# Two-layer transformer with gated delta, sliding-window and memory attention, gated FFN

A Trainium2 kernel in Tile, and a series of changes to it. Each change is traced through the code, then its result is given.

The kernel keeps the residual as eight tiles `self.x` of 128 features by 512 tokens and runs two layers over them, each a mixing stage followed by a gated FFN. The projection matmuls take operands split into a high and a low part (`split`, `mm3`) and accumulate in PSUM tiles drawn from tagged slots by `bank`; VectorE and ScalarE evacuate them. Squares of `self.x` are summed in `self.acc`, from which `rstd_from` builds the norm factor that is applied after the projections. In layer 1 the attention steps of earlier heads are placed between the matmuls of later projections through `between`. The framework derives the data dependencies and slot waits from tile accesses, and `use` and `fn` add edges that keep activations behind the right table load.

## The inputs

The reference program's inputs, by name, type and shape:

~~~text
x: float32 [1, 512, 1024]
mem: float32 [1, 256, 1024]
positions: int32 [1, 512]
ln_mix: float32 [2, 1024]
ln_ffn: float32 [2, 1024]
ln_mem: float32 [1024]
w_mem_kv: float32 [2, 1024, 512]
w_out: float32 [2, 1024, 1024]
w_gate_up: float32 [2, 1024, 5632]
w_down: float32 [2, 2816, 1024]
gdn_w_in: float32 [1, 1024, 3340]
gdn_conv: float32 [1, 4, 2304]
gdn_A_log: float32 [1, 6]
gdn_dt_bias: float32 [1, 6]
gdn_norm: float32 [1, 128]
swa_w_q: float32 [1, 1024, 1024]
swa_sinks: float32 [1, 12]
ln_kv: float32 [1024]
w_kv: float32 [1024, 256]
ln_final: float32 [1024]
~~~

## The kernel

This version passes the check below. Parts that the changes do not touch are left out, as marked.

~~~python
import math
from contextlib import ExitStack, contextmanager
import numpy as np
import concourse.bass as bass
import concourse.tile as tile
from concourse import mybir
F32 = mybir.dt.float32
F32R = mybir.dt.float32r
I32 = mybir.dt.int32
AF = mybir.ActivationFunctionType
ALU = mybir.AluOpType
AX = mybir.AxisListType
PSUM = bass.MemoryType.PSUM
DRAM = bass.MemoryType.DRAM
P = 128
T = 512
D = 1024
KD = D // P
H = 6
NC = 4
NH = H * NC
ML = 256
DFF = 2816
FT = DFF // P
EPS = 1e-6
LINE = 64
SHIFT, SPARE = 52, 64
NEG = -1e30
BASE = 32
NB = P // BASE
LN_EXP = "natural_log_exp_and_others"
SILU_SIN = "silu_and_others"
G_MIX, G_FFN, G_MEM, G_KV, G_FIN = (0, 8), (16, 24), 32, 40, 48
G_CONV = 56
G_GDN = G_CONV + 18 * 4
G_N = G_GDN + 1
C_ID, C_U, C_CAUS, C_BAND = 0, 128, 256, 384
C_SEL, C_INV, C_SIGN = 640, 652, 653
C_N = 654
INV_FREQ = [float.fromhex(s) for s in (
    "0x1.0000000000000p+0", "0x1.8d275e0000000p-3", "0x1.3411900000000p-5", "0x1.ddee9c0000000p-8",
    "0x1.72ba440000000p-10", "0x1.1f91f00000000p-12", "0x1.be21880000000p-15", "0x1.5a0f4e0000000p-17")]
SHUFFLE = list(range(8, 16)) + list(range(8)) + list(range(16, 32))
def _pieces(value, bits, n):
    out = []
    for _ in range(n - 1):
        q = 2.0 ** (math.floor(math.log2(abs(value))) - bits + 1)
        p = math.floor(value / q) * q
        out.append(p)
        value -= p
    out.append(float(np.float32(value)))
    return out
# ... lines 53 to 69 left out
class Builder:
    def __init__(self, tc, a):
        self.tc, self.nc, self.a = tc, tc.nc, a
        self.n = 0
        self.table, self.table_ins, self.table_users = None, None, []
    def t(self, pool, shape, dtype=F32, tag=None, bufs=None, name=None):
        self.n += 1
        nm = f"{name or tag}_{self.n}"
        kw = {}
        if tag is not None:
            kw["tag"] = tag
        if bufs is not None:
            kw["bufs"] = bufs
        width = LINE // mybir.dt.size(dtype)
        n = math.prod(shape[1:])
        if pool.space not in (PSUM, DRAM) and n % width:
            flat = pool.tile([shape[0], -(-n // width) * width], dtype, name=nm, **kw)[:, :n]
            if len(shape) == 2:
                return flat
            names = "abcdef"[:len(shape) - 1]
            return flat.rearrange(f"p ({' '.join(names)}) -> p {' '.join(names)}", **dict(zip(names, shape[1:])))
        return pool.tile(shape, dtype, name=nm, **kw)
    @contextmanager
    def banks(self, **bufs):
        with self.tc.tile_pool(name="ps", bufs=1, space=PSUM, reuse_waits="tile") as pool:
            self.pp, self.pbufs = pool, bufs
            yield
    def bank(self, tag, shape=(P, T)):
        return self.t(self.pp, list(shape), F32, tag, self.pbufs[tag])
    def nosync(self, ins, after):
        self.tc.add_manual_dep(
            ins, after.name,
            mybir.DependencyInfo(mybir.DependencyClass.NoSync, mybir.DependencyReason.DATA),
            reason="order of activations")
    def use(self, table):
        if self.table == table:
            return
        pre = self.nc.scalar.preload_act_table_set(table).ins
        if self.table_ins is not None:
            self.nosync(pre, self.table_ins)
        for u in self.table_users:
            self.nosync(pre, u)
        self.table, self.table_ins, self.table_users = table, pre, []
    def fn(self, out, in_, func, **kw):
        ins = self.nc.scalar.activation(out, in_, func, **kw).ins
        self.nosync(ins, self.table_ins)
        self.table_users.append(ins)
        return ins
    def copy(self, out, in_, **kw):
        self.copied = self.nc.scalar.activation(out, in_, AF.Copy, **kw).ins
    def square(self, out, in_):
        return self.nc.scalar.activation(out, in_, AF.Square).ins
    def mm(self, out, lhsT, rhs, start=True, stop=True, more=False):
        return self.nc.tensor.matmul(out, lhsT, rhs, start=start, stop=stop, skip_group_check=more).ins
    def tr(self, out, in_):
        k = in_.shape[0]
        return self.nc.tensor.transpose(out, in_, self.ident[:k, :k]).ins
    def tt(self, eng, out, a, b, op):
        return eng.tensor_tensor(out=out, in0=a, in1=b, op=op).ins
    def stt(self, out, in0, scalar, in1, op0, op1):
        self.nc.vector.scalar_tensor_tensor(out=out, in0=in0, scalar=scalar, in1=in1, op0=op0, op1=op1)
    def ts(self, out, in0, s1, op0, s2=None, op1=None):
        kw = {} if op1 is None else {"op1": op1}
        self.nc.vector.tensor_scalar(out=out, in0=in0, scalar1=s1, scalar2=s2, op0=op0, **kw)
    def pair(self, pool, tag=None, bufs=None):
        if tag is None:
            tag, bufs = "", KD
        return tuple(self.t(pool, [P, T], F32R, tag + p, bufs) for p in "hl")
    def split(self, src, hi, lo, eng=None):
        self.copy(hi, src)
        self.tt(eng or self.nc.vector, lo, src, hi.bitcast(F32), ALU.subtract)
    def split_gain(self, src, gain, hi, lo):
        self.copy(hi, src, scale=gain)
        self.stt(lo, src, gain, hi.bitcast(F32), ALU.mult, ALU.subtract)
    def load(self, src, pool=None, bufs=2):
        raw = self.t(pool or self.wpool, [P, D], F32, "wraw", bufs)[:, :src.shape[1]]
        self.nc.sync.dma_start(raw, src)
        return raw
    def parts(self):
        return [self.t(self.wpool, [P, D + SPARE], F32R, t, 3) for t in ("whi", "wlo")]
    def weight(self, src, eng=None, raw=None, parts=1, pool=None, tags=("whi", "wlo"), bufs=3):
        raw = self.load(src) if raw is None else raw
        n = raw.shape[1]
        if pool is None:
            hi, lo = (x[:, :n] for x in self.parts())
        else:
            hi, lo = (self.t(pool, [P, D], F32R, t, bufs)[:, :n] for t in tags)
        for i in range(parts):
            s = slice(i * n // parts, (i + 1) * n // parts)
            self.split(raw[:, s], hi[:, s], lo[:, s], eng or self.weng)
        return hi, lo
    def mm3(self, ps, w, k, act, start, stop, more=False):
        (wh, wl), (ah, al) = w, act
        s = slice(k * P, (k + 1) * P)
        self.mm(ps, wh[:, s], ah, start, False, more)
        self.mm(ps, wh[:, s], al, False, False, more)
        self.mm(ps, wl[:, s], ah, False, stop, more)
    def project(self, src, acts, tag="pj", order=range(KD), w=None, between=None):
        w = self.weight(src) if w is None else w
        ps = self.bank(tag)
        for n, k in enumerate(order):
            self.mm3(ps, w, k, acts[k], n == 0, n == KD - 1)
            for step in (between or {}).get(n, ()):
                step()
        return ps
    def rsqrt(self, out, in_, mean, eps=None):
        self.fn(out, in_, AF.Ln, scale=1.0 / mean, bias=self.eps if eps is None else eps)
        self.fn(out, out, AF.Exp, scale=-0.5)
    def rstd_of(self, tiles, pool, out, after=None):
        ps = self.bank("g")[:, :tiles[0].shape[1]]
        for k in range(0, KD, 2):
            two = []
            for x in tiles[k:k + 2]:
                sq = self.t(pool, [P, x.shape[1]], F32, "sq", 6)
                two.append(sq)
                ins = self.square(sq, x)
                if after is not None:
                    self.nosync(ins, after)
            self.tt(self.nc.vector, two[0], two[0], two[1], ALU.add)
            self.mm(ps, self.ones, two[0], k == 0, k == KD - 2)
        self.rsqrt(out, ps, D)
    def build(self):
        tc, nc, a = self.tc, self.nc, self.a
        with ExitStack() as st:
            opened = lambda name, **kw: tc.tile_pool(name=name, bufs=1, reuse_waits="tile", **kw)
            pool = lambda name, **kw: st.enter_context(opened(name, **kw))
            cp = pool("const")
            self.wpool, self.apool = pool("w"), pool("acta")
            self.dpool = pool("scratch", space=DRAM)
            self.load_constants(cp)
            pool("edge", side="right").tile([P, 8], F32, name="edge")
            self.weng = nc.vector
            with opened("layer0", side="right") as self.mpool:
                with self.banks(pj=3, g=2, sc=3):
                    with opened("early", side="right") as ep:
                        self.mem_and_norm(ep)
                        self.gates(ep)
                    with opened("gdn", side="right") as gp:
                        mix = self.gdn(gp)
                    self.bpool, xp = pool("actb"), pool("x")
                    self.x = [self.t(xp, [P, T], F32, f"x{k}") for k in range(KD)]
                    for k in range(KD):
                        nc.sync.dma_start(self.x[k], a["xT"][:, k, :])
                    self.rstd, self.cosT, self.sinT = (self.t(xp, [P, T], F32, n) for n in ("rstd", "cosT", "sinT"))
                    h = self.output(xp, 0, mix, self.bpool)
            with opened("ffn0", side="right") as fp, self.banks(pj=2, g=6):
                self.ffn(fp, xp, 0, h, self.apool, rope=True)
            with self.banks(pj=2, qk=1, pt=4):
                with opened("swa", side="right") as sp:
                    mix, rest = self.swa(sp, xp)
                    h = self.output(xp, 1, mix, self.apool, rest)
            with opened("ffn1", side="right") as fp, self.banks(pj=2, g=6):
                self.ffn(fp, xp, 1, h, self.bpool)
    def load_constants(self, cp):
        nc, a = self.nc, self.a
        c = self.t(cp, [P, C_N], F32, "consts")
        g = self.t(cp, [P, G_N], F32, "gains")
        s = self.t(cp, [P, 24], F32, "small")
        nc.sync.dma_start(g, a["gains"])
        self.consts, self.gains, self.small = c, g, s
# ... lines 230 to 242 left out
    def fetch_constants(self):
        self.nc.sync.dma_start(self.consts, self.a["consts"])
        self.nc.sync.dma_start(self.small, self.a["small"].partition_broadcast(P))
    def gain(self, base, k):
        return self.gains[:, base + k:base + k + 1]
    def mem_and_norm(self, ep):
# ... lines 249 to 252 left out
        ml = self.t(ep, [P, KD, ML], F32R, "ml")
        self.use(LN_EXP)
        early = lambda src: self.load(src, ep, 6)
        raw = [self.t(ep, [P, D], F32, "wraw", 6)]
        for k in range(0, KD, 2):
# ... lines 258 to 276 left out
        mem_stats = lambda after: self.memory_stats(ep, mem, mr, after)
        def keys(layer):
            ps, ks = [], []
            for m in range(2):
                w = self.weight(None, nc.vector, raw[4 * layer + m], 1 if m + layer else 2)
                ps.append(self.bank("sc" if layer else "pj")[:, :ML])
                for k in range(KD):
                    self.mm3(ps[m], w, k, (mh[:, k, :], ml[:, k, :]), k == 0, k == KD - 1)
            if layer == 0:
                mem_stats(self.copied)
            for m in range(2):
                kt = self.t(ep, [P, ML], F32, "kt", 2) if layer else self.t(self.mpool, [P, ML], F32, f"mk{m}")
                self.tt(nc.vector, kt, ps[m], mr, ALU.mult)
                if layer:
                    self.keep(kt, "mk", m)
                ks.append(kt)
            return ks
        def values(layer):
            vs = []
            w = [self.weight(None, nc.vector, raw[4 * layer + 2 + j]) for j in range(2)]
            for j in range(2):
                ps = self.bank("pj" if j or not layer else "sc")[:, :ML]
                s = slice(j * P, (j + 1) * P)
                for k in range(KD):
                    wh, wl = w[k // 4]
                    c = slice((k % 4) * ML, (k % 4 + 1) * ML)
                    self.mm(ps, mh[:, k, s], wh[:, c], k == 0, False)
                    self.mm(ps, ml[:, k, s], wh[:, c], False, False)
                    self.mm(ps, mh[:, k, s], wl[:, c], False, k == KD - 1)
                vt = self.t(ep, [P, ML], F32, "kt", 2) if layer else self.t(self.mpool, [P, ML], F32, f"mv{j}")
                self.copy(vt, ps, scale=mc[:, j:j + 1])
                if layer:
                    self.keep(vt, "mv", j)
                vs.append(vt)
            return vs
        def norm():
            self.h, self.hx = [], [x[:, k, :] for k in range(KD)]
            for k in range(KD):
                self.h.append(self.pair(self.apool))
                xk = x[:, k, :]
                self.stt(xk, xk, self.gain(G_MIX[0], k), xr, ALU.mult, ALU.mult)
                self.split(xk, *self.h[k])
# ... lines 319 to 325 left out
    def memory_stats(self, ep, mem, mr, after):
        self.rstd_of([mem[:, k, :] for k in range(KD)], ep, mr, after=after)
    def memory_columns(self, mr, mc):
        pc = self.bank("g")
        for j in range(2):
            self.mm(pc[:, j:j + 1], mr[0:1, j * P:(j + 1) * P], self.one[0:1])
        self.copy(mc, pc[:, 0:2])
    def keep(self, src, name, m):
        if m == 0:
            self.kept[name] = self.t(self.dpool, [P, 2, ML], F32, name)
        self.nc.sync.dma_start(self.kept[name][:, m, :], src)
    def fetch(self, sp, name):
        out = self.t(sp, [P, 2, ML], F32, name)
        self.nc.sync.dma_start(out, self.kept[name])
        return [out[:, m, :] for m in range(2)]
    def gates(self, ep):
# ... lines 342 to 387 left out
        self.tt(nc.vector, self.glc, pg[:, NH:2 * NH], self.ngc, ALU.add)
    def normed(self, m, between=None):
        return self.project(self.a["win"][m], self.h, between=between)
    def conv_tile(self, m, out, between=None):
        ps = self.normed(m, between)
        tap = lambda j: self.gains[:, G_CONV + 4 * m + j:G_CONV + 4 * m + j + 1]
        self.copy(out, ps, scale=tap(3))
        for j in (2, 1, 0):
            s = 3 - j
            self.stt(out[:, s:], ps[:, :T - s], tap(j), out[:, s:], ALU.mult, ALU.add)
        return out
    def gdn(self, gp):
# ... lines 400 to 407 left out
        DT = [self.t(gp, [P, NC, P], F32, f"DT{h}") for h in range(H)]
# ... lines 409 to 413 left out
        N = [every[:, h * NC:(h + 1) * NC, :] for h in range(H)]
        ss = self.t(gp, [P, NH], F32, "ss")
        self.weng = nc.vector
        def key(h):
            k = self.conv_tile(H + h, self.t(gp, [P, T], F32, f"kn{h}"))
            self.fn(k, k, AF.Silu)
            kn.append(k)
# ... lines 421 to 480 left out
        ts = []
        def query(h, between=None):
            own = self.t(gp, [P, T], F32, "qv", 5) if h < H - 1 else self.t(gp, [P, 4 * T], F32, "big")[:, :T]
            ts.append(self.conv_tile(h, own, between))
# ... lines 485 to 513 left out
        AT = DT
        vt = []
        def values(heads):
            vs = {}
            def value(h):
                vs[h] = self.conv_tile(2 * H + h, self.t(gp, [P, T], F32, "qv", 5))
                self.fn(vs[h], vs[h], AF.Silu)
            value(heads[0])
            for h in heads:
                if h + 1 in heads:
                    value(h + 1)
                v = vs[h]
                ps = self.bank("g")
                for c in range(NC):
                    self.tr(ps[:, chunk(c)], v[:, chunk(c)])
                self.tt(nc.vector, N[h], c4(ps), wide(ir[h]), ALU.mult)
                vt.append(N[h])
        S = [None] * H
        def scan(heads, chunks=range(NC)):
            for c in chunks:
                for h in heads:
                    S[h] = self.scan_step(gp, h, c, S[h], kn[h], Tt[h], kg[h], vt[h], qg[h], AT[h], br[h])
# ... lines 536 to 565 left out
    def base_inverse(self, gp, base_in):
# ... lines 567 to 571 left out
        L = big(0)
        nc.sync.dma_start(L.rearrange("p a b -> p (a b)"), base_in.rearrange("n b e -> (n b) e"))
        X = big(1)
# ... lines 575 to 626 left out
    def scan_step(self, gp, h, c, S, kn, Tt, kg, vt, qg, AT, br):
# ... lines 628 to 631 left out
        if S is None:
            R = vt[:, c, :]
        else:
            self.mm(ps[:, 0, :], kn[:, s], S)
            R = self.t(gp, [P, P], F32, "R", 3)
# ... lines 637 to 653 left out
    def attend(self, pool, q, kk, vv, m, out, sinks):
# ... lines 655 to 659 left out
        sm, pf = [None] * NC, [None] * NC
        def score(n0, spare=False):
            if n0 == 0:
                s["stats"] = self.t(pool, [P, 4, 2 * NC], F32, "stats", 3 if own else 2)
            tile = self.t(pool, [P, 2, 2, 2 * P], F32, "sm", 6 if own else 2)
            sm[n0:n0 + 2] = [tile[:, n] for n in range(2)]
            mx, den, nm, es = (s["stats"][:, i, :] for i in range(4))
            if spare:
                ps = [self.bank("pt", [P, 2, 2 * P]) for _ in range(2)]
            elif own:
                two = self.bank("qk", [P, 2, 2, 2 * P])
                ps = [two[:, b] for b in range(2)]
            else:
                ps = [self.bank("sc" if n0 else "g", [P, 2, 2 * P]) for _ in range(2)]
            for n in (n0, n0 + 1):
                ks = slice((n - 1) * P if n else 0, (n + 1) * P) if win else slice(0, ML)
                c0 = P if win and n == 0 else 0
                for b in range(2):
                    self.mm(ps[b][:, n - n0, c0:], q[half[b], n * P:(n + 1) * P], kk[half[b], ks])
            for b in range(2):
                i = b * NC + n0
                if win:
                    for n in (n0, n0 + 1):
                        c0 = 0 if n else P
                        nc.vector.tensor_tensor_reduce(
                            out=sm[n][:, b, c0:], in0=ps[b][:, n - n0, c0:], in1=self.band[:, c0:], scale=1.0,
                            scalar=NEG, op0=ALU.add, op1=ALU.max, accum_out=mx[:, b * NC + n:b * NC + n + 1])
                else:
                    nc.vector.tensor_reduce(out=mx[:, i:i + 2], in_=ps[b], op=ALU.max, axis=AX.X)
                    self.ts(nm[:, i:i + 2], mx[:, i:i + 2], -0.125, ALU.mult)
                    for n in (n0, n0 + 1):
                        i = b * NC + n
                        self.fn(sm[n][:, b, :], ps[b][:, n - n0, :], AF.Exp, scale=0.125, bias=nm[:, i:i + 1],
                                accum_out=den[:, i:i + 1])
        def exps():
            mx, den, nm, es = (s["stats"][:, i, :] for i in range(4))
            sk = sinks.unsqueeze(2).to_broadcast([P, 2, NC])
            v4 = lambda ap: ap.rearrange("p (b n) -> p b n", b=2)
            self.stt(v4(mx), v4(mx), 0.125, sk, ALU.mult, ALU.max)
            self.ts(nm, mx, -1.0, ALU.mult)
            self.tt(nc.vector, v4(es), v4(nm), sk, ALU.add)
            self.fn(es, es, AF.Exp)
            for n in range(NC):
                c0 = 0 if n else P
                for b in range(2):
                    i = b * NC + n
                    self.fn(sm[n][:, b, c0:], sm[n][:, b, c0:], AF.Exp, scale=0.125, bias=nm[:, i:i + 1],
                            accum_out=den[:, i:i + 1])
        def scale():
            mx, den, nm, es = (s["stats"][:, i, :] for i in range(4))
            if win:
                self.tt(nc.vector, den, den, es, ALU.add)
            nc.vector.reciprocal(den, den)
            for n in range(NC):
                k0 = 1 if win and n == 0 else 0
                p = sm[n][:, :, k0 * P:]
                dn = den.rearrange("p (b n) -> p n b", b=2)[:, n, :]
                for b in range(2):
                    if n % 2:
                        self.copy(p[:, b], p[:, b], scale=dn[:, b:b + 1])
                    else:
                        self.ts(p[:, b], p[:, b], dn[:, b:b + 1], ALU.mult)
        def turn(n0):
            for n in (n0, n0 + 1):
                k0 = 1 if win and n == 0 else 0
                pt = self.bank("pt" if own else "g", [P, 2, 2, P])
                for j in range(k0, 2):
                    for b in range(2):
                        self.tr(pt[:, j, b, :], sm[n][:, b, j * P:(j + 1) * P])
                pf[n] = self.t(pool, [P, 2, 2, P], F32, "pf", NC if own else 2)
                if own and n == 3:
                    nc.vector.tensor_copy(pf[n][:, k0:], pt[:, k0:])
                else:
                    self.copy(pf[n][:, k0:], pt[:, k0:])
                    self.turned = self.copied
        def weigh(n0):
            if n0 == 0:
                s["o"] = self.bank("pt" if own else "sc")
            o = s["o"]
            for n in (n0, n0 + 1):
                for j in range(1 if win and n == 0 else 0, 2):
                    for b in range(2):
                        v = vv[n - 1 + j][:, half[b]] if win else vv[j][:, m * P + 64 * b:m * P + 64 * b + 64]
                        self.mm(o[half[b], n * P:(n + 1) * P], v, pf[n][:, j, b, :], win and n == 0 or j == 0, j == 1)
            if n0:
                self.split(o, *out)
        steps = {"exps": exps, "scale": scale, "soften": scale, "score1p": lambda: score(2, True)}
        for name, f in (("score", score), ("turn", turn), ("sum", weigh)):
            for i in range(2):
                steps[f"{name}{i}"] = lambda f=f, i=i: f(2 * i)
        return steps
    def output(self, xp, layer, mix, hpool, ahead=None):
        nc, a = self.nc, self.a
        self.weng = nc.vector
        h = []
        self.acc = None
        rows = {}
        def row(m, *ks):
            if m not in rows:
                if m % 3 < 2:
                    ps = self.bank("pj")
                elif "g" in self.pbufs:
                    ps = self.bank("g")
                else:
                    ps = self.bank("qk", [P, 2, T])[:, 0]
                rows[m] = self.weight(a["wout"][layer, m]), ps, []
            w, ps, done = rows[m]
            for k in ks:
                self.mm3(ps, w, k, mix[k], not done, len(done) == KD - 1)
                done.append(k)
            if len(done) < KD:
                return
            self.tt(nc.vector, self.x[m], ps, self.x[m], ALU.add)
            hl = self.pair(hpool)
            self.split_gain(self.x[m], self.gain(G_FFN[layer], m), *hl)
            h.append(hl)
            self.acc = self.accumulate(xp, self.acc, self.x[m])
        if ahead is not None:
            ahead(row)
        for m in range(len(h), KD):
            row(m, 6, 7, 0, 1, 2, 3, 4, 5)
        return h
    def ffn(self, fp, xp, layer, h, apool, rope=False):
        nc, a = self.nc, self.a
        self.exact(xp)
        acc = self.acc
        acts, sums, open_pairs, places = [], [], [], []
        col = lambda f, up: a["wgu"][layer, 2 * f + up]
        def norm():
            self.rstd_from(acc)
            self.use(SILU_SIN)
        def gate(f, between=None):
            ps = self.project(col(f, 0), h, "pj", between=between)
            sums.append(self.token_sums(fp, layer, f, h))
            return ps
        def gated(ps):
            g = self.t(fp, [P, T], F32, "fg", 4)
            self.tt(nc.vector, g, ps, self.rstd, ALU.mult)
            self.fn(g, g, AF.Silu)
            return g
        def put(u):
            n = len(acts)
            acts.append(self.pair(apool) if n < KD else self.pair(fp, f"ac{n}"))
            self.split(u, *acts[-1])
        def ring():
            if not places:
                for _ in range(3):
                    two = self.parts()
                    places.extend(tuple(x[:, SHIFT + i * T:SHIFT + (i + 1) * T] for x in two) for i in range(2))
            places.append(places.pop(0))
            return places[-1]
        def begin(f, up, by, tag, bufs, then):
            o = [self.t(fp, [P, T], F32, tag, bufs) for _ in range(2)]
            steps = self.quarters(fp, [col(f + i, up) for i in range(2)], sums, by, o, ring)
            next(steps)
            end()
            next(steps)
            open_pairs.append((steps, then, o))
            return o
        def end():
            if open_pairs:
                steps, then, o = open_pairs.pop()
                next(steps, None)
                for x in o:
                    then(x)
        def add(x, ps, t=slice(0, T)):
            d = self.t(fp, [P, T], F32, "fu", 3)[:, t]
            self.tt(nc.vector, d, ps, self.rstd[:, t], ALU.mult)
            self.tt(nc.vector, x, d, x, ALU.add)
        for f0, half in ((0, 12), (12, 10)):
            acts.clear()
            places.clear()
            whole = []
            if f0 == 0:
                two = [gate(0), gate(1, {2: [norm]})]
                whole += [gated(ps) for ps in two]
                whole += [gated(gate(f)) for f in (2, 3)]
            for f in range(f0, f0 + half, 2):
                if whole:
                    g = [whole.pop(0) for _ in range(2)]
                else:
                    g = begin(f, 0, (self.rstd, self.rstd), "fg", 4, lambda x: self.fn(x, x, AF.Silu))
                begin(f, 1, g, "fu", 3, put)
            end()
            self.acc = None
            tail = KD - 2 if f0 and layer else KD
            down = lambda m, j, n, **kw: self.weight(a["wdn"][layer, m][:, (f0 + j) * P:(f0 + j + n) * P], **kw)
            for m in range(tail):
                ps = self.bank("pj")
                for j in (0, 6):
                    n = min(6, half - j)
                    w = down(m, j, n)
                    for k in range(n):
                        self.mm3(ps, w, k, acts[j + k], j + k == 0, j + k == half - 1)
                add(self.x[m], ps)
                if f0 and (layer or m < KD - 1):
                    self.acc = self.accumulate(xp, self.acc, self.x[m])
                if rope and f0 == 0 and m == 0:
                    self.rope_tables(fp)
        if tail < KD:
            parts = (slice(0, T // 2), slice(T // 2, T))
            own = dict(pool=fp, tags=("T", "T"), bufs=8)
            w = {m: [down(m, j, n, **(own if m == KD - 1 else {})) for j, n in ((0, 6), (6, half - 6))] for m in range(tail, KD)}
            outs = [[self.t(fp, [P, D], F32, "T", 8).rearrange("p (k t) -> p k t", k=4) for _ in range(2)] for t in parts]
            for o, t in zip(outs, parts):
                for k in range(tail):
                    self.copy(o[k // 4][:, k % 4, :], self.x[k][:, t], scale=self.gain(G_FIN, k))
            ends = []
            for t in parts:
                acc = self.acc[:, t]
                for m in range(tail, KD):
                    ps = self.bank("pj")[:, t]
                    for k in range(half):
                        self.mm3(ps, w[m][k // 6], k % 6, [x[:, t] for x in acts[k]], k == 0, k == half - 1)
                    x = self.x[m][:, t]
                    add(x, ps, t)
                    sq = self.t(fp, [P, T], F32, "fg", 4)[:, t]
                    self.square(sq, x)
                    if m < KD - 1:
                        self.tt(nc.vector, acc, acc, sq, ALU.add)
                ends.append(self.final(fp, (acc, sq), t))
            for (ps, r), o, t in zip(ends, outs, parts):
                self.store(ps, r, o, t, tail)
    def token_sums(self, fp, layer, j, h):
        q = T // 2
        if j == 0:
            self.minus = self.minuses[layer]
            self.ts(self.minus, self.gains[:, G_FFN[layer] + 4:G_FFN[layer] + 8], -1.0, ALU.mult)
        g0, g1 = (self.gain(G_FFN[layer], j + i) for i in (0, 4))
        n1 = self.minus[:, j:j + 1]
        x0, x1 = self.x[j], self.x[j + 4]
        c = self.t(fp, [P, q], F32, "fs", 3)
        raw = [self.t(fp, [P, T], F32, "fu", 3) for _ in range(2)]
        t = [x[:, i * q:(i + 1) * q] for x in raw for i in range(2)]
        self.ts(c, x0[:, q:], g0, ALU.mult)
        self.stt(t[0], x0[:, :q], g0, c, ALU.mult, ALU.subtract)
        self.stt(t[1], x1[:, q:], n1, t[0], ALU.mult, ALU.subtract)
        self.stt(t[2], x1[:, q:], g1, c, ALU.mult, ALU.subtract)
        self.stt(t[3], x1[:, :q], n1, t[1], ALU.mult, ALU.subtract)
        hl = [self.t(fp, [P, D], F32R, "T", 8) for _ in range(2)]
        for x, i in zip(raw, (0, T)):
            self.split(x, *(o[:, i:i + T] for o in hl))
        parts = {f"t{i + 1}": [x[:, i * q:(i + 1) * q] for x in hl] for i in range(4)}
        parts["11"] = [x[:, :q] for x in h[j]]
        parts["21"], parts["22"] = ([x[:, i * q:(i + 1) * q] for x in h[j + 4]] for i in range(2))
        return parts
    def quarters(self, fp, src, sums, by, u, ring):
        nc = self.nc
        q = T // 2
# ... lines 909 to 914 left out
        nc.gpsimd.dma_start(s3, a21, accum_op=ALU.add)
        last = self.t(fp, [P, T], F32, "wraw", 2)
        nc.sync.dma_start(last, a22)
        pa, pb, pc = (self.bank("g")[:, :q] for _ in range(3))
        def product(ps, raw, b, first):
            w = ring()
            self.split(raw, *w)
            for j in range(4):
                self.mm3(ps, w, j, sums[j][b], first and j == 0, j == 3, not first)
        def held(ps):
            o = self.t(fp, [P, q], F32, "fs", 3)
            self.copy(o, ps)
            return o
        product(pa, a1[:, :T], "11", True)
        p1 = held(pa)
        product(pc, s1, "t1", True)
        p5 = held(pc)
        yield
        self.tt(nc.vector, a1[:, :T], s1, a1[:, :T], ALU.add)
        product(pa, a1[:, :T], "t2", False)
        u2 = held(pa)
        product(pb, a1[:, T:], "21", True)
        self.tt(nc.vector, u[0][:, :q], pb, p1, ALU.add)
        self.tt(nc.vector, a1[:, T:], a1[:, :T], a1[:, T:], ALU.add)
        product(pc, a1[:, T:], "22", False)
        self.tt(nc.vector, u[0][:, q:], pc, u2, ALU.add)
        self.tt(nc.vector, u[0], u[0], by[0], ALU.mult)
        product(pa, s3, "t3", False)
        self.stt(u[1][:, q:], pa, -1.0, p5, ALU.mult, ALU.subtract)
        self.tt(nc.vector, u[1][:, q:], u[1][:, q:], by[1][:, q:], ALU.mult)
        yield
        product(pa, last, "t4", False)
        self.stt(u[1][:, :q], pa, -1.0, by[1][:, :q], ALU.mult, ALU.mult)
    def exact(self, xp):
        hi, lo = (self.t(xp, [P, T], F32R, "sq", 2) for _ in range(2))
        self.split(self.acc, hi, lo)
        self.acc = hi, lo
    def rstd_from(self, acc, tag="g"):
        self.use(LN_EXP)
        ps = self.bank(tag)
        for i, part in enumerate(acc):
            self.mm(ps, self.onesr, part, i == 0, i == 1)
        self.rsqrt(self.rstd, ps, D)
    def accumulate(self, pool, acc, x):
        if acc is None:
            acc = self.t(pool, [P, T], F32, "sqa", 1)
            self.square(acc, x)
            return acc
        sq = self.t(pool, [P, T], F32, "sq", 2)
        self.square(sq, x)
        self.tt(self.nc.vector, acc, acc, sq, ALU.add)
        return acc
    def rope_tables(self, pool):
        nc, a = self.nc, self.a
        pi = self.t(pool, [P, T], I32, "wraw", 2)
        nc.sync.dma_start(pi, a["positions"].partition_broadcast(P))
        r = self.t(pool, [P, T], F32, "ws", 4)
        n = self.t(pool, [P, T], F32, "fu", 3)
        nc.vector.tensor_copy(r, pi)
        self.ts(r, r, self.consts[:, C_INV:C_INV + 1], ALU.mult)
        magic = 1.5 * 2.0 ** 23
        for turn in (2 * math.pi * 4096, 2 * math.pi):
            self.ts(n, r, float(np.float32(1.0 / turn)), ALU.mult, magic, ALU.add)
            self.ts(n, n, -magic, ALU.add)
            for part in _pieces(turn, 7, 5):
                self.stt(r, n, -part, r, ALU.mult, ALU.add)
        self.ts(r, r, math.pi * (1 - 1e-7), ALU.min, -math.pi * (1 - 1e-7), ALU.max)
        sn = self.t(pool, [P, T], F32, "ws", 4)
        self.fn(sn, r, AF.Sin)
        self.ts(self.sinT, sn, self.consts[:, C_SIGN:C_SIGN + 1], ALU.mult)
        self.ts(r, r, math.pi / 2, ALU.add)
        self.ts(n, r, math.pi, ALU.is_gt, -2 * math.pi, ALU.mult)
        self.tt(nc.vector, r, r, n, ALU.add)
        self.ts(r, r, math.pi * (1 - 1e-7), ALU.min, -math.pi * (1 - 1e-7), ALU.max)
        self.fn(self.cosT, r, AF.Sin)
    def rope(self, pool, ps, q):
        nc = self.nc
        s = self.t(pool, [P, T], F32, "rs", 2)
        nc.vector.stream_shuffle(s, ps, SHUFFLE)
        self.tt(nc.vector, q, ps, self.cosT, ALU.mult)
        self.tt(nc.vector, s, s, self.sinT, ALU.mult)
        self.tt(nc.vector, q, q, s, ALU.add)
    def swa(self, sp, xp):
        nc, a = self.nc, self.a
        memK, memV = self.fetch(sp, "mk"), self.fetch(sp, "mv")
        hk, h, qs, mix = [], [], {}, {}
        def normed(t, base, pool):
            for k in range(KD):
                t.append(self.pair(pool))
                self.split_gain(self.x[k], self.gain(base, k), *t[k])
        normed(h, G_MIX[1], self.apool)
        self.acc = self.accumulate(xp, self.acc, self.x[KD - 1])
        self.exact(xp)
        sinks = self.small[:, 12:24].rearrange("p (b t) -> p t b", b=2)
        kk, vv = [], []
        def begin():
            self.rstd_from(self.acc, "pt")
            for table in (self.cosT, self.sinT):
                self.tt(nc.vector, table, table, self.rstd, ALU.mult)
        def queries(t, between=None):
            take(t, self.project(a["wq"][t], h, between=between))
        def take(t, ps):
            qs[t] = self.t(sp, [P, T], F32, "q", 3)
            if t < 6:
                self.rope(sp, ps, qs[t])
            else:
                self.tt(nc.vector, qs[t], ps, self.rstd, ALU.mult)
            mix[t] = self.pair(self.bpool)
            att[t] = self.attend(sp, qs[t], kk[0] if t < 6 else memK[t - 6], vv if t < 6 else memV, t if t < 6 else t - 6,
                                 mix[t], sinks[:, t, :] if t < 6 else None)
        def keys(between):
            kk.append(self.t(sp, [P, T], F32, "ks"))
            self.rope(sp, self.project(a["wkv"][0], hk, between=between), kk[0])
        def values(between):
            ps = self.project(a["wkv"][1], hk, between=between)
            v = self.t(sp, [P, T], F32, "rs", 2)
            self.tt(nc.vector, v, ps, self.rstd, ALU.mult)
            vv.append(v)
        def transpose_values():
            v = vv.pop()
            pt = self.bank("pt")
            for c in range(NC):
                self.tr(pt[:, c * P:(c + 1) * P], v[:, c * P:(c + 1) * P])
            vt = self.t(sp, [P, NC, P], F32, "vt")
            self.copy(vt.rearrange("p c i -> p (c i)"), pt)
            vv.extend(vt[:, c, :] for c in range(NC))
        att = {}
        step = lambda t, *names: [att[t][n] for n in names]
        first = self.project(a["wq"][6], h)
        normed(hk, G_KV, self.bpool)
        second = self.project(a["wq"][7], h, between={2: [begin]})
        take(6, first)
        take(7, second)
        keys({3: step(6, "score0", "score1p")})
        values({4: step(6, "scale")})
        queries(0, {5: step(6, "turn0", "turn1") + step(7, "score0", "score1p") + [transpose_values]
                       + step(6, "sum0", "sum1") + step(7, "scale")})
        queries(1, {5: step(7, "turn0", "turn1") + step(0, "score0", "score1p") + step(7, "sum0", "sum1") + step(0, "exps")})
        queries(2, {5: step(1, "score0", "score1p") + step(0, "scale") + step(1, "exps")})
        for t in range(2, 5):
            queries(t + 1, {5: step(t - 2, "turn0", "turn1") + step(t, "score0", "score1p") + step(t - 2, "sum0", "sum1")
                               + step(t - 1, "scale") + step(t, "exps")})
        def rest(row):
            do = lambda t, *names: [f() for f in step(t, *names)]
            row(0, 6, 7, 0, 1, 2)
            do(3, "turn0", "turn1"), do(5, "score0", "score1p"), do(3, "sum0", "sum1")
            do(4, "scale"), do(5, "exps")
            row(1, 6, 7, 0, 1, 2)
            row(0, 3)
            row(1, 3)
            do(4, "turn0", "turn1")
            do(5, "scale")
            row(2, 6, 7, 0, 1)
            do(4, "sum0", "sum1"), do(5, "turn0")
            row(2, 2, 3)
            row(0, 4)
            do(5, "turn1", "sum0", "sum1")
            row(1, 4)
            row(2, 4)
            row(0, 5)
            row(1, 5)
            row(2, 5)
        return [mix[t] for t in range(KD)], rest
    def final(self, fp, squares, t):
        self.use(LN_EXP)
        ps = self.bank("g")[:, t]
        for k, sq in enumerate(squares):
            self.mm(ps, self.ones, sq, k == 0, k == len(squares) - 1)
        l, r = (self.t(fp, [P, T], F32, "ws", 4)[:, t] for _ in range(2))
        self.fn(l, ps, AF.Ln, scale=1.0 / D, bias=self.eps)
        self.fn(ps, l, AF.Exp, scale=-0.5)
        self.fn(r, l, AF.Exp, scale=-0.5)
        return ps, r
    def store(self, ps, r, o, t, done):
        nc = self.nc
        rows = self.a["out"][t.start // (T // 2)]
        wide = lambda f: f.unsqueeze(1).to_broadcast([P, 2, t.stop - t.start])
        two = lambda k: o[k // 4][:, k % 4:k % 4 + 2, :]
        send = lambda k: nc.sync.dma_start(rows[:, k:k + 2, :], two(k))
        self.tt(nc.gpsimd, two(0), two(0), wide(r), ALU.mult)
        for k in range(2, done, 2):
            self.tt(nc.vector, two(k), two(k), wide(ps), ALU.mult)
            send(k)
        for k in range(done, KD):
# ... lines 1099 to 1101 left out
def layout(i):
    f = lambda n: np.ascontiguousarray(i[n])
    cols = lambda v: v.reshape(-1, P).T
    def tiles(w, order=None):
        k, m = w.shape
        t = w.reshape(k // P, P, m // P, P).transpose(2, 1, 0, 3).reshape(m // P, P, k)
        return np.ascontiguousarray(t if order is None else t[order])
    x, mem = f("x")[0], f("mem")[0]
    rows = lambda v: np.ascontiguousarray(v.T.reshape(KD, P, -1).transpose(1, 0, 2))
    mix, ffn = f("ln_mix"), f("ln_ffn")
    conv = f("gdn_conv")[0].reshape(4, 18, P).transpose(2, 1, 0).reshape(P, 72)
# ... lines 1113 to 1139 left out
def kernel(**inputs):
# ... lines 1141 to 1144 left out
    aps = {n: nc.dram_tensor(f"in_{n}", v.shape, mybir.dt.from_np(v.dtype), kind="ExternalInput").ap()
           for n, v in arrays.items()}
    aps["out"] = nc.dram_tensor("out_0_dram", (2, P, KD, T // 2), F32, kind="ExternalOutput").ap()
# ... lines 1148 to 1153 left out
~~~

## The check

Each version is built for the chip and then run in the instruction-level simulator with its race detector on. The run must end, and the outputs must be finite and agree with the reference within bounds. A version can fail by a data race (a PSUM bank conflict among them), a semaphore race, a deadlock, NaN or inf, wrong values, a read of memory that it has not written, or a refusal by the build. The simulator fills memory that was never written with NaN and refuses most reads of bytes that still belong to an earlier tile. Tile gives a tile its slot at its first write; tiles of one tag take their slots in the order in which the code first writes them, while other ready work may be reordered; a deadlock over slots is found when the kernel is built.

## Change 1, to the kernel above

~~~diff
--- before.py
+++ after.py
@@ -785,14 +785,11 @@
         acc = self.acc
         acts, sums, open_pairs, places = [], [], [], []
         col = lambda f, up: a["wgu"][layer, 2 * f + up]
-        def norm():
-            self.rstd_from(acc)
-            self.use(SILU_SIN)
-        def gate(f, between=None):
-            ps = self.project(col(f, 0), h, "pj", between=between)
-            sums.append(self.token_sums(fp, layer, f, h))
-            return ps
-        def gated(ps):
+        def gate(f):
+            ps = self.project(col(f, 0), h, "pj")
+            if f == 0:
+                self.rstd_from(acc)
+                self.use(SILU_SIN)
             g = self.t(fp, [P, T], F32, "fg", 4)
             self.tt(nc.vector, g, ps, self.rstd, ALU.mult)
             self.fn(g, g, AF.Silu)
@@ -830,10 +827,9 @@
             acts.clear()
             places.clear()
             whole = []
-            if f0 == 0:
-                two = [gate(0), gate(1, {2: [norm]})]
-                whole += [gated(ps) for ps in two]
-                whole += [gated(gate(f)) for f in (2, 3)]
+            while f0 == 0 and len(whole) < 4:
+                whole.append(gate(len(whole)))
+                sums.append(self.token_sums(fp, layer, len(sums), h))
             for f in range(f0, f0 + half, 2):
                 if whole:
                     g = [whole.pop(0) for _ in range(2)]
~~~

The change folds `norm`, `gate` and `gated` into one `gate` that computes `self.rstd` right after the first projection, and calls `token_sums` after each gated tile. Two things are to be checked: whether `self.rstd` and the `SILU_SIN` table are in place before the first multiply and Silu use them, and whether `sums[j]` holds tile `j`'s parts when `quarters` reads it.

`gate(0)` ends its `project`, then calls `self.rstd_from(acc)`, which calls `self.use(LN_EXP)` and writes `self.rstd` by Ln and Exp, and then `self.use(SILU_SIN)`. The multiply by `self.rstd` and `self.fn(g, g, AF.Silu)` come after. The multiply reads the tile that Exp wrote, a tracked dependency; `use` puts the new load behind every activation in `table_users`, and `fn` puts Silu behind that load. Through tile 3 the only other activations are the copies in `split`, and the Trainium skill's page "ScalarE: Activation LUTs" has copy in every table set.

`len(whole)` gives `gate` 0 to 3, and `len(sums)`, evaluated before the append, gives `token_sums` 0 to 3. So `sums[j]` is built from `self.x[j]`, `self.x[j + 4]`, `h[j]` and `h[j + 4]`, all produced by `output`. The first `begin` follows the `while` loop, so `quarters` finds four entries, and the second half neither reruns the loop nor clears `sums`. Eight "T" tiles fill eight slots, four gated tiles fill four "fg" slots, and each "fu" pair is drained by its own `split` calls.

Verdict: it passes the check.

Result: the version passed the check.

## Change 2, to the kernel above

~~~diff
--- before.py
+++ after.py
@@ -214,7 +214,7 @@
                     h = self.output(xp, 0, mix, self.bpool)
             with opened("ffn0", side="right") as fp, self.banks(pj=2, g=6):
                 self.ffn(fp, xp, 0, h, self.apool, rope=True)
-            with self.banks(pj=2, qk=1, pt=4):
+            with self.banks(pj=2, g=1, qk=1, pt=2, sc=1):
                 with opened("swa", side="right") as sp:
                     mix, rest = self.swa(sp, xp)
                     h = self.output(xp, 1, mix, self.apool, rest)
@@ -719,22 +719,29 @@
                         self.copy(p[:, b], p[:, b], scale=dn[:, b:b + 1])
                     else:
                         self.ts(p[:, b], p[:, b], dn[:, b:b + 1], ALU.mult)
-        def turn(n0):
-            for n in (n0, n0 + 1):
-                k0 = 1 if win and n == 0 else 0
-                pt = self.bank("pt" if own else "g", [P, 2, 2, P])
-                for j in range(k0, 2):
+        def turn(n0, spare=False):
+            pts = {}
+            first = lambda n: 1 if win and n == 0 else 0
+            if spare:
+                two = self.bank("qk", [P, 2, 2, 2, P])
+            def transposes(n):
+                pts[n] = two[:, n - n0] if spare else self.bank("pt" if own else "g", [P, 2, 2, P])
+                for j in range(first(n), 2):
                     for b in range(2):
-                        self.tr(pt[:, j, b, :], sm[n][:, b, j * P:(j + 1) * P])
+                        self.tr(pts[n][:, j, b, :], sm[n][:, b, j * P:(j + 1) * P])
+            def copies(n):
                 pf[n] = self.t(pool, [P, 2, 2, P], F32, "pf", NC if own else 2)
-                if own and n == 3:
-                    nc.vector.tensor_copy(pf[n][:, k0:], pt[:, k0:])
+                if own and n == 2:
+                    nc.vector.tensor_copy(pf[n][:, first(n):], pts[n][:, first(n):])
                 else:
-                    self.copy(pf[n][:, k0:], pt[:, k0:])
+                    self.copy(pf[n][:, first(n):], pts[n][:, first(n):])
                     self.turned = self.copied
+            order = [(f, n) for n in (n0, n0 + 1) for f in (transposes, copies)]
+            for f, n in sorted(order, key=lambda x: x[0] is copies) if spare else order:
+                f(n)
         def weigh(n0):
             if n0 == 0:
-                s["o"] = self.bank("pt" if own else "sc")
+                s["o"] = self.bank("sc")
             o = s["o"]
             for n in (n0, n0 + 1):
                 for j in range(1 if win and n == 0 else 0, 2):
@@ -743,7 +750,8 @@
                         self.mm(o[half[b], n * P:(n + 1) * P], v, pf[n][:, j, b, :], win and n == 0 or j == 0, j == 1)
             if n0:
                 self.split(o, *out)
-        steps = {"exps": exps, "scale": scale, "soften": scale, "score1p": lambda: score(2, True)}
+        steps = {"exps": exps, "scale": scale, "soften": scale,
+                 "score1p": lambda: score(2, True), "turn1q": lambda: turn(2, True)}
         for name, f in (("score", score), ("turn", turn), ("sum", weigh)):
             for i in range(2):
                 steps[f"{name}{i}"] = lambda f=f, i=i: f(2 * i)
@@ -756,13 +764,7 @@
         rows = {}
         def row(m, *ks):
             if m not in rows:
-                if m % 3 < 2:
-                    ps = self.bank("pj")
-                elif "g" in self.pbufs:
-                    ps = self.bank("g")
-                else:
-                    ps = self.bank("qk", [P, 2, T])[:, 0]
-                rows[m] = self.weight(a["wout"][layer, m]), ps, []
+                rows[m] = self.weight(a["wout"][layer, m]), self.bank(("pj", "pj", "g")[m % 3]), []
             w, ps, done = rows[m]
             for k in ks:
                 self.mm3(ps, w, k, mix[k], not done, len(done) == KD - 1)
~~~

The change redivides the PSUM banks around `swa`, moves `weigh` to "sc" and every third output row to "g", and restructures `turn` with an optional "qk" path. Two things are to be checked: whether the unchanged `swa` schedule can always get its "pt" tiles from two slots, and whether the one-slot "sc" and "g" tiles are each released before the next tile of that tag is written.

"pt" tiles are written by `rstd_from(self.acc, "pt")`, `score1p`, `turn` and `transpose_values`. `score1p` needs two at once, and its own VectorE and ScalarE reads empty both. `turn` without `spare` runs `transposes(n)` then `copies(n)` for one `n` at a time; the other two callers take one tile and read it themselves. In code order at most two are live, and no release waits for later code. `turn1q` is never scheduled. A "qk" tile of 1024 floats spans two banks, so the tags need 2 + 1 + 2 + 2 + 1 = 8, the count in the Trainium skill's page "PSUM — Partial Sum Buffer".

`weigh(0)` opens `s["o"]` in "sc", and `weigh(2)` ends with `self.split(o, *out)`, its last reader. Every list in `swa` and `rest` places "sum0" and "sum1" of a head side by side, so eight heads use the slot in turn. With `own`, set in lines left out, true in `swa`, "g" there serves only rows 2 and 5. `row(2, 5)` completes row 2's eight `k` and adds the bank into `self.x[2]`; row 5 opens in the later loop of `output`. The copy now on VectorE for `n == 2` moves the same slice.

Verdict: it passes the check.

Result: the version passed the check.

## Change 3, on top of change 2

~~~diff
--- before.py
+++ after.py
@@ -787,14 +787,11 @@
         acc = self.acc
         acts, sums, open_pairs, places = [], [], [], []
         col = lambda f, up: a["wgu"][layer, 2 * f + up]
-        def norm():
-            self.rstd_from(acc)
-            self.use(SILU_SIN)
-        def gate(f, between=None):
-            ps = self.project(col(f, 0), h, "pj", between=between)
-            sums.append(self.token_sums(fp, layer, f, h))
-            return ps
-        def gated(ps):
+        def gate(f):
+            ps = self.project(col(f, 0), h, "pj")
+            if f == 0:
+                self.rstd_from(acc)
+                self.use(SILU_SIN)
             g = self.t(fp, [P, T], F32, "fg", 4)
             self.tt(nc.vector, g, ps, self.rstd, ALU.mult)
             self.fn(g, g, AF.Silu)
@@ -832,10 +829,9 @@
             acts.clear()
             places.clear()
             whole = []
-            if f0 == 0:
-                two = [gate(0), gate(1, {2: [norm]})]
-                whole += [gated(ps) for ps in two]
-                whole += [gated(gate(f)) for f in (2, 3)]
+            while f0 == 0 and len(whole) < 4:
+                whole.append(gate(len(whole)))
+                sums.append(self.token_sums(fp, layer, len(sums), h))
             for f in range(f0, f0 + half, 2):
                 if whole:
                     g = [whole.pop(0) for _ in range(2)]
@@ -854,7 +850,7 @@
                     for k in range(n):
                         self.mm3(ps, w, k, acts[j + k], j + k == 0, j + k == half - 1)
                 add(self.x[m], ps)
-                if f0 and (layer or m < KD - 1):
+                if f0:
                     self.acc = self.accumulate(xp, self.acc, self.x[m])
                 if rope and f0 == 0 and m == 0:
                     self.rope_tables(fp)
@@ -951,9 +947,9 @@
         hi, lo = (self.t(xp, [P, T], F32R, "sq", 2) for _ in range(2))
         self.split(self.acc, hi, lo)
         self.acc = hi, lo
-    def rstd_from(self, acc, tag="g"):
+    def rstd_from(self, acc):
         self.use(LN_EXP)
-        ps = self.bank(tag)
+        ps = self.bank("g")
         for i, part in enumerate(acc):
             self.mm(ps, self.onesr, part, i == 0, i == 1)
         self.rsqrt(self.rstd, ps, D)
@@ -1005,17 +1001,15 @@
                 t.append(self.pair(pool))
                 self.split_gain(self.x[k], self.gain(base, k), *t[k])
         normed(h, G_MIX[1], self.apool)
-        self.acc = self.accumulate(xp, self.acc, self.x[KD - 1])
         self.exact(xp)
         sinks = self.small[:, 12:24].rearrange("p (b t) -> p t b", b=2)
         kk, vv = [], []
-        def begin():
-            self.rstd_from(self.acc, "pt")
-            for table in (self.cosT, self.sinT):
-                self.tt(nc.vector, table, table, self.rstd, ALU.mult)
         def queries(t, between=None):
-            take(t, self.project(a["wq"][t], h, between=between))
-        def take(t, ps):
+            ps = self.project(a["wq"][t], h, between=between)
+            if len(qs) == 0:
+                self.rstd_from(self.acc)
+                for table in (self.cosT, self.sinT):
+                    self.tt(nc.vector, table, table, self.rstd, ALU.mult)
             qs[t] = self.t(sp, [P, T], F32, "q", 3)
             if t < 6:
                 self.rope(sp, ps, qs[t])
@@ -1034,7 +1028,7 @@
             vv.append(v)
         def transpose_values():
             v = vv.pop()
-            pt = self.bank("pt")
+            pt = self.bank("g")
             for c in range(NC):
                 self.tr(pt[:, c * P:(c + 1) * P], v[:, c * P:(c + 1) * P])
             vt = self.t(sp, [P, NC, P], F32, "vt")
@@ -1042,35 +1036,32 @@
             vv.extend(vt[:, c, :] for c in range(NC))
         att = {}
         step = lambda t, *names: [att[t][n] for n in names]
-        first = self.project(a["wq"][6], h)
+        queries(6)
         normed(hk, G_KV, self.bpool)
-        second = self.project(a["wq"][7], h, between={2: [begin]})
-        take(6, first)
-        take(7, second)
-        keys({3: step(6, "score0", "score1p")})
-        values({4: step(6, "scale")})
-        queries(0, {5: step(6, "turn0", "turn1") + step(7, "score0", "score1p") + [transpose_values]
-                       + step(6, "sum0", "sum1") + step(7, "scale")})
-        queries(1, {5: step(7, "turn0", "turn1") + step(0, "score0", "score1p") + step(7, "sum0", "sum1") + step(0, "exps")})
+        queries(7)
+        keys({2: step(6, "score0", "score1p")})
+        values({2: step(6, "soften"), 3: step(7, "score0", "score1p")})
+        queries(0, {4: step(6, "turn0") + [transpose_values] + step(6, "turn1q", "sum0", "sum1") + step(7, "soften")})
+        queries(1, {5: step(7, "turn0") + step(0, "score0") + step(7, "turn1", "sum0") + step(0, "score1") + step(7, "sum1") + step(0, "exps")})
         queries(2, {5: step(1, "score0", "score1p") + step(0, "scale") + step(1, "exps")})
         for t in range(2, 5):
-            queries(t + 1, {5: step(t - 2, "turn0", "turn1") + step(t, "score0", "score1p") + step(t - 2, "sum0", "sum1")
-                               + step(t - 1, "scale") + step(t, "exps")})
+            queries(t + 1, {5: step(t - 2, "turn0") + step(t, "score0") + step(t - 2, "turn1", "sum0")
+                               + step(t, "score1") + step(t - 2, "sum1") + step(t - 1, "scale") + step(t, "exps")})
         def rest(row):
             do = lambda t, *names: [f() for f in step(t, *names)]
             row(0, 6, 7, 0, 1, 2)
-            do(3, "turn0", "turn1"), do(5, "score0", "score1p"), do(3, "sum0", "sum1")
+            do(3, "turn0"), do(5, "score0"), do(3, "turn1", "sum0"), do(5, "score1"), do(3, "sum1")
             do(4, "scale"), do(5, "exps")
             row(1, 6, 7, 0, 1, 2)
             row(0, 3)
             row(1, 3)
-            do(4, "turn0", "turn1")
+            do(4, "turn0", "turn1q")
             do(5, "scale")
             row(2, 6, 7, 0, 1)
-            do(4, "sum0", "sum1"), do(5, "turn0")
+            do(4, "sum0", "sum1"), do(5, "turn0", "turn1q")
             row(2, 2, 3)
             row(0, 4)
-            do(5, "turn1", "sum0", "sum1")
+            do(5, "sum0", "sum1")
             row(1, 4)
             row(2, 4)
             row(0, 5)
~~~

The change computes `self.rstd` after the first projection in `ffn` and `swa`, moves the last accumulation from `swa` into `ffn`, and reorders the attention steps, using `turn1q`. Two things are to be checked: whether `self.acc` counts each `self.x[k]` once before `exact`, and whether the single "qk" slot shared by `score` and `turn1q` is always released before its next tile is written.

In layer 0 `tail` is 8, so `if f0:` accumulates `self.x[0]` to `self.x[7]` in the second half, and the call in `swa` is gone: eight squares, 1024 terms, divided by `D`. Layer 1 runs `m` to 5 there, as its condition already did. `queries(6)` finds `qs` empty, so `self.rstd` is computed and both tables are scaled once, before `qs[6]`, `rope` and `v` use them. In `ffn`, `gate(0)` sets `self.rstd` and the table before the first multiply and Silu, and `sums` gets entries 0 to 3 before any `begin`.

"qk" takes sixteen tiles: eight from `score0`, five from `score1` (heads 0, 2, 3, 4, 5) and three from `turn1q` (6, 4, 5). Each `score` reads its tile out into `sm` and `mx` itself. `turn1q` sorts both `transposes` before both `copies`, and those copies are the last readers. No step opens a second "qk" tile before its own is read.

"sc" is held from "sum0" to "sum1" with at most one `score1`, on "qk", between. "g" goes in turn to `rstd_from`, `transpose_values`, row 2 and row 5. "pt" never needs more than two, and `pf` never more than four.

Verdict: it passes the check.

Result: the version passed the check.
